# A change to a kernel

A Trainium2 kernel in Tile. Each change is traced through the code before it is run; then its result is given, and at the end why.

## The inputs

From the reference program:

~~~python
D_MODEL = 2048
BATCH = 1
SEQ = 512
DEPTH = 1
CHUNK = 64
Q_BLOCK = 128
EPS = 1e-6
SB_HEADS = 8
SB_HEAD_DIM = 128
SB_WIDTH = SB_HEADS * SB_HEAD_DIM
MLA_HEADS = 8
MLA_NOPE_DIM = 128
MLA_ROPE_DIM = 64
MLA_QK_DIM = MLA_NOPE_DIM + MLA_ROPE_DIM
MLA_V_DIM = 128
MLA_WIDTH = MLA_HEADS * MLA_V_DIM
Q_LORA_RANK = 512
KV_LORA_RANK = 256
ROPE_THETA = 10000.0
D_MIX = SB_WIDTH + MLA_WIDTH
IN_SPLITS = (SB_WIDTH, SB_WIDTH, SB_WIDTH, SB_WIDTH,
             Q_LORA_RANK, KV_LORA_RANK, MLA_ROPE_DIM, MLA_WIDTH)
D_IN = sum(IN_SPLITS)
kernel_name = 'hybrid_stickbreak_mla_block'
_drawn_inputs = setup_inputs
def setup_inputs(seed: int = 0) -> dict:
    key = jax.random.key(seed)
    ks = jax.random.split(key, 12)
    f32 = jnp.float32
    x = jax.random.normal(ks[0], (BATCH, SEQ, D_MODEL), f32)
    positions = jnp.broadcast_to(jnp.arange(SEQ, dtype=jnp.int32)[None, :], (BATCH, SEQ))
    pre_norm_w = 1.0 + 0.05 * jax.random.normal(ks[1], (DEPTH, D_MODEL), f32)
    w_in = jax.random.normal(ks[2], (DEPTH, D_MODEL, D_IN), f32) * D_MODEL ** -0.5
    q_norm_w = 1.0 + 0.05 * jax.random.normal(ks[3], (DEPTH, Q_LORA_RANK), f32)
    w_q_up = jax.random.normal(ks[4], (DEPTH, Q_LORA_RANK, MLA_HEADS * MLA_QK_DIM), f32) * Q_LORA_RANK ** -0.5
    kv_norm_w = 1.0 + 0.05 * jax.random.normal(ks[5], (DEPTH, KV_LORA_RANK), f32)
    w_kv_up = jax.random.normal(ks[6], (DEPTH, KV_LORA_RANK, MLA_HEADS * (MLA_NOPE_DIM + MLA_V_DIM)), f32) * KV_LORA_RANK ** -0.5
    w_out = jax.random.normal(ks[7], (DEPTH, D_MIX, D_MODEL), f32) * D_MIX ** -0.5
    post_norm_w = 1.0 + 0.05 * jax.random.normal(ks[8], (DEPTH, D_MODEL), f32)
    return {'x': x, 'positions': positions, 'pre_norm_w': pre_norm_w, 'w_in': w_in,
            'q_norm_w': q_norm_w, 'w_q_up': w_q_up, 'kv_norm_w': kv_norm_w, 'w_kv_up': w_kv_up,
            'w_out': w_out, 'post_norm_w': post_norm_w}
def setup_inputs(seed=0):
    import zlib
    import numpy as np
    out = dict(_drawn_inputs(seed))
    spreads = {}
    factors = {'q_norm_w': 8.0, 'kv_norm_w': 5.421}
    for name, (base, spread) in spreads.items():
        noise = np.random.default_rng([zlib.crc32(name.encode()), seed]).standard_normal(out[name].shape)
        drawn = base * np.exp(spread * noise) if base else spread * noise
        out[name] = __import__('jax').numpy.asarray(drawn.astype(out[name].dtype))
    for name, factor in factors.items():
        out[name] = (out[name] * factor).astype(out[name].dtype)
    return out
~~~

## The kernel

This version passes the check below. Lines that stand in the diff are not repeated here, as marked.

~~~python
import math
from contextlib import ExitStack
import numpy as np
import concourse.bass as bass
import concourse.tile as tile
from concourse import mybir
from concourse._compat import with_exitstack
F32 = mybir.dt.float32
F32R = mybir.dt.float32r
BF16 = mybir.dt.bfloat16
I32 = mybir.dt.int32
AF = mybir.ActivationFunctionType
ALU = mybir.AluOpType
AX = mybir.AxisListType
PSUM = bass.MemoryType.PSUM
P = 128
S = 512
D = 2048
NK = D // P
NB = S // P
H = 8
EPS = 1e-6
NEG = -1.0e30
SB_SCALE = 1.0 / math.sqrt(128.0)
MLA_SCALE = 1.0 / math.sqrt(192.0)
# ... lines 26 to 32 stand in the diff
    m, e = math.frexp(v)
    return math.ldexp(float(round(math.ldexp(m, n))), e - n)
def _parts(v, widths):
    out = []
    for n in widths:
        c = _bits(v, n)
        out.append(c)
        v -= c
    out.append(v)
    return out
@with_exitstack
def block(ctx: ExitStack, tc: tile.TileContext, a: dict):
# ... lines 45 to 62 stand in the diff
            dve.tensor_tensor(out=lo, in0=src, in1=hi.bitcast(F32), op=ALU.subtract)
        else:
            act.activation(out=hi, in_=src, func=AF.Copy, scale=scale)
            dve.scalar_tensor_tensor(out=lo, in0=src, scalar=scale, in1=hi.bitcast(F32), op0=ALU.mult, op1=ALU.subtract)
    def weights(src, n):
        raw = ring.tile([P, 1024], F32, tag="raw", name="raw", bufs=N_RAW)
        nc.sync.dma_start(out=raw[:, :n], in_=src)
        hi = ring.tile([P, 1024], F32R, tag="whi", name="whi", bufs=N_HI)
# ... lines 71 to 83 stand in the diff
        hi, lo = g(f"hh{k}", F32R), g(f"hl{k}", F32R)
# ... lines 85 to 103 stand in the diff
            for j in range(8):
# ... lines 105 to 129 stand in the diff
    rq_pos = const.tile([P, NB], F32, name="rq_pos")
# ... lines 131 to 239 stand in the diff
    def latent_t(cs, r, nchunk, w, name):
        for b in range(NB):
# ... lines 242 to 280 stand in the diff
    def rounded(src, scale, name):
        t = sm(name)
        dve.tensor_scalar(out=t, in0=src, scalar1=scale, scalar2=MAGIC, op0=ALU.mult, op1=ALU.add)
        dve.tensor_scalar(out=t, in0=t, scalar1=-MAGIC, scalar2=None, op0=ALU.add)
        return t
# ... lines 286 to 293 stand in the diff
        dve.tensor_tensor(out=t, in0=t, in1=w, op=ALU.subtract)
# ... lines 295 to 300 stand in the diff
    mid = rounded(ang, 2.0 ** -8, "mid")
# ... lines 302 to 311 stand in the diff
    dve.tensor_scalar(out=ang, in0=ang, scalar1=SIN_MAX, scalar2=-SIN_MAX, op0=ALU.min, op1=ALU.max)
    sin = sm("sin")
    act.activation(out=sin, in_=ang, func=AF.Sin)
    neg = sm("neg")
    dve.tensor_scalar(out=neg, in0=ang, scalar1=-1.0, scalar2=None, op0=ALU.mult)
    dve.tensor_tensor(out=ang, in0=ang, in1=neg, op=ALU.max)
    dve.tensor_scalar(out=ang, in0=ang, scalar1=-1.0, scalar2=math.pi / 2, op0=ALU.mult, op1=ALU.add)
    cos = sm("cos")
    act.activation(out=cos, in_=ang, func=AF.Sin)
    tabs = {}
    for nm, s in (("k", 1.0), ("q", MLA_SCALE)):
        ct = const.tile([P, NB, 2, 32], F32, name="cos_" + nm)
        st = const.tile([P, NB, 2, 32], F32, name="sin_" + nm)
        cv, sv = cos.rearrange("p (b f) -> p b f", b=NB), sin.rearrange("p (b f) -> p b f", b=NB)
        for half in range(2):
# ... lines 327 to 334 stand in the diff
        w = small.tile([P, 2, 32], F32, tag="kro", name="krw", bufs=4)
        dve.tensor_tensor(out=u, in0=x, in1=ct[:, b], op=ALU.mult)
        dve.tensor_tensor(out=w, in0=x[:, ::-1, :], in1=st[:, b], op=ALU.mult)
        dve.tensor_tensor(out=u, in0=u, in1=w, op=ALU.add)
        u = u.rearrange("p s f -> p (s f)")
        st_h = small.tile([P, 2, 64], F32R, tag="krh", name="krh", bufs=2)
        st_l = small.tile([P, 2, 64], F32R, tag="krh", name="krl", bufs=2)
        for i in range(2):
            split(st_h[:, i], st_l[:, i], u)
        pe.transpose(tokens(ktp[0], b), st_h.rearrange("p s f -> p (s f)"), ident_r)
        pe.transpose(tokens(ktp[1], b), st_l.rearrange("p s f -> p (s f)"), ident_r)
# ... lines 346 to 490 stand in the diff
    x, pos = np.asarray(x)[0], np.asarray(positions)[0]
    w = np.asarray(w_in)[0].reshape(NK, P, -1)
    wq, wkv = np.asarray(w_q_up)[0].reshape(4, P, H, 192), np.asarray(w_kv_up)[0].reshape(2, P, H, 256)
    cols = []
    for h in range(H):
        cols += [h * P, 1024 + h * P, 3072 + h * P]
    cols += [4928 + h * P for h in range(H)]
    w_t = np.stack([w[:, :, o:o + P].reshape(2, 8, P, P).transpose(0, 2, 1, 3).reshape(2, P, 1024) for o in cols])
    def grouped(o, n):
        return w[:, :, o:o + n].reshape(8, 2, P, n).transpose(0, 2, 1, 3).reshape(8, P, 2 * n)
    w_head = np.concatenate([
        wq[..., :128].transpose(2, 1, 0, 3).reshape(H, P, 512),
        wkv[..., :128].transpose(2, 1, 0, 3).reshape(H, P, 256),
    ], axis=2)
    return {
        "xt": c(x.T.reshape(NK, P, S)),
        "x": c(x),
        "pos": c(pos.reshape(NB, P).T),
        "pre_w": c(np.asarray(pre_norm_w)[0].reshape(NK, P).T),
        "q_w": c(np.asarray(q_norm_w)[0].reshape(4, P).T),
        "kv_w": c(np.asarray(kv_norm_w)[0].reshape(2, P).T),
        "post_w": c(np.asarray(post_norm_w)),
        "w_t": c(w_t),
# ... lines 514 to 523 stand in the diff
    import concourse.bacc as bacc
    from concourse.bass_utils import run_bass_kernel_spmd
    arrays = _layout(**inputs)
    nc = bacc.Bacc("TRN2", target_bir_lowering=False, num_devices=1)
    aps = {n: nc.dram_tensor("in_" + n, v.shape, mybir.dt.from_np(v.dtype), kind="ExternalInput").ap() for n, v in arrays.items()}
    aps["out"] = nc.dram_tensor("out_0", (S, D), F32, kind="ExternalOutput").ap()
    with tile.TileContext(nc) as tc:
        block(tc, aps)
    r = run_bass_kernel_spmd(nc, [{"in_" + n: v for n, v in arrays.items()}], core_ids=[0])
    return r.results[0]["out_0"].reshape(1, S, D)
~~~

## The check

Each version is built for the chip and then run in the instruction-level simulator with its race detector on. The run must end, and the outputs must be finite and agree with the reference within bounds. A version can fail by a data race, a semaphore race, a deadlock, NaN or inf, wrong values, a read of memory that it has not written, or a refusal by the build. The simulator fills memory that was never written with NaN and refuses most reads of bytes that still belong to an earlier tile. Tile gives a tile its slot at its first write; tiles of one tag take their slots in the order in which the code first writes them, while other ready work may be reordered; a deadlock over slots is found when the kernel is built.

## Change 1, to the kernel above

~~~diff
--- before.py
+++ after.py
@@ -26,7 +26,7 @@
 MAGIC = 12582912.0
 TWO_PI = 2.0 * math.pi
 SIN_MAX = 3.1415925
-N_SLOTS = 77
+SLOTS = {"g": 46, "q4": 4, "row": 6, "tr": 4, "t": 4, "gt": 2, "mv": 4, "qrt": 4}
 N_RAW = 3
 N_HI = 3
 def _bits(v, n):
@@ -45,18 +45,26 @@
     nc = tc.nc
     act, dve, pool, pe = nc.scalar, nc.vector, nc.gpsimd, nc.tensor
     const = ctx.enter_context(tc.tile_pool(name="const", bufs=1))
-    gen = ctx.enter_context(tc.tile_pool(name="gen", bufs=N_SLOTS))
+    gen = ctx.enter_context(tc.tile_pool(name="gen", bufs=1))
+    dram = ctx.enter_context(tc.tile_pool(name="dram", bufs=1, space=bass.MemoryType.DRAM))
     ring = ctx.enter_context(tc.tile_pool(name="ring", bufs=N_RAW))
-    small = ctx.enter_context(tc.tile_pool(name="small", bufs=8))
+    small = ctx.enter_context(tc.tile_pool(name="small", bufs=4))
     tiny = ctx.enter_context(tc.tile_pool(name="tiny", bufs=16))
-    psp = ctx.enter_context(tc.tile_pool(name="psp", bufs=4, space=PSUM))
-    psa = ctx.enter_context(tc.tile_pool(name="psa", bufs=4, space=PSUM))
-    def g(name, dt=F32):
-        return gen.tile([P, S], dt, tag="g", name=name)
+    psum = ctx.enter_context(tc.tile_pool(name="psum", bufs=4, space=PSUM))
+    def g(name, dt=F32, tag="g"):
+        return gen.tile([P, S], dt, tag=tag, name=name, bufs=SLOTS[tag])
     def bank(name, dt=F32):
-        return psp.tile([P, S], dt, tag="ps", name=name)
-    def abank(name, dt=F32):
-        return psa.tile([P, S], dt, tag="at", name=name)
+        return psum.tile([P, S], dt, tag="ps", name=name, bufs=4)
+    def zbank(name, dt=F32):
+        return psum.tile([P, S], dt, tag="z", name=name, bufs=2)
+    def tbank(name, dt=F32):
+        return psum.tile([P, S], dt, tag="t", name=name, bufs=2)
+    def sm(name):
+        return g(name, tag="row")[:, :P]
+    def tn(name, n=1):
+        return tiny.tile([P, n], F32, tag="tiny", name=name)
+    def tokens(t, b):
+        return t[:, b * P:(b + 1) * P]
     def split(hi, lo, src, scale=None):
         if scale is None:
             act.copy(out=hi, in_=src)
@@ -71,13 +79,49 @@
         lo = ring.tile([P, 1024], F32R, tag="wlo", name="wlo", bufs=N_HI)
         split(hi[:, :n], lo[:, :n], raw[:, :n])
         return hi, lo
+    def small_weights(src, n):
+        raw = ring.tile([P, 768], F32, tag="mraw", name="mraw", bufs=1)
+        nc.sync.dma_start(out=raw[:, :n], in_=src)
+        hi = ring.tile([P, 768], F32R, tag="mhi", name="mhi", bufs=1)
+        lo = ring.tile([P, 768], F32R, tag="mlo", name="mlo", bufs=1)
+        split(hi[:, :n], lo[:, :n], raw[:, :n])
+        return hi, lo
     def mm3(out, sth, stl, mvh, mvl, first, last):
         pe.matmul(out=out, lhsT=sth, rhs=mvh, start=first, stop=False)
         pe.matmul(out=out, lhsT=sth, rhs=mvl, start=False, stop=False)
         pe.matmul(out=out, lhsT=stl, rhs=mvh, start=False, stop=last)
     pre_w = const.tile([P, NK], F32, name="pre_w")
     nc.sync.dma_start(out=pre_w, in_=a["pre_w"])
+    mhalf = const.tile([P, 8], F32, name="mhalf")
+    pool.memset(mhalf, -0.5)
+    zero = const.tile([P, 1], F32, name="zero")
+    pool.memset(zero, 0.0)
+    warm = tn("warm")
+    act.activation(out=warm, in_=zero, func=AF.Square)
+    ones = const.tile([P, P], F32, name="ones")
+    pool.memset(ones, 1.0)
+    ident = const.tile([P, P], F32, name="ident")
+    pool.affine_select(out=ident, in_=ones, compare_op=ALU.is_equal, fill=0.0, base=0, pattern=[[-1, P]], channel_multiplier=1)
+    ident_r = const.tile([P, P], F32R, name="ident_r")
+    ident_b = const.tile([P, P], BF16, name="ident_b")
+    zeros = sm("zeros")
+    pool.memset(zeros, 0.0)
+    m_sb32 = sm("m_sb32")
+    pool.affine_select(out=m_sb32, in_=zeros, compare_op=ALU.is_gt, fill=NEG, base=0, pattern=[[-1, P]], channel_multiplier=1)
+    m_sb = const.tile([P, P], BF16, name="m_sb")
+    m_mla = const.tile([P, P], BF16, name="m_mla")
+    pool.memset(m_mla, 0.0)
+    pool.memset(m_mla[:64, 64:], NEG)
+    rstd_bc = const.tile([P, S], F32, name="rstd_bc")
+    def rms_factor(name, ss, n, cols):
+        m = tn(name + "_m", cols)
+        dve.tensor_scalar(out=m, in0=ss, scalar1=1.0 / n, scalar2=EPS, op0=ALU.mult, op1=ALU.add)
+        r = const.tile([P, cols], F32, name=name)
+        pool.tensor_tensor(out=r, in0=m, in1=mhalf[:, :cols], op=ALU.pow)
+        return r
     hh, hl = [], []
+    ssx = const.tile([P, NB, 4], F32, name="ssx")
+    x_pieces = [(b, i) for b in range(NB) for i in range(4)]
     def load_h(k):
         xk = g(f"xt{k}")
         nc.sync.dma_start(out=xk, in_=a["xt"][k])
@@ -85,19 +129,27 @@
         split(hi, lo, xk, scale=pre_w[:, k:k + 1])
         hh.append(hi)
         hl.append(lo)
-    def tokens(t, b):
-        return t[:, b * P:(b + 1) * P]
-    def group_proj(pieces, width, per, banks, with_h=False):
-        for i, src in enumerate(pieces):
-            if with_h:
-                for k in range(i * per, (i + 1) * per):
+    def square_x(n):
+        for b, i in x_pieces[:n]:
+            xx = g(f"xs{b}_{i}")
+            nc.sync.dma_start(out=xx, in_=a["x"][b * P:(b + 1) * P, i * S:(i + 1) * S])
+            act.activation(out=xx, in_=xx, func=AF.Square, accum_out=ssx[:, b, i:i + 1])
+        del x_pieces[:n]
+    def group_proj(src, width, banks, first=False):
+        cuts = [(0, 1), (1, 2)] if first else [(0, 2)]
+        cuts += [(k, k + 2) for k in range(2, NK, 2)]
+        for k0, k1 in cuts:
+            if first:
+                for k in range(k0, k1):
                     load_h(k)
-            wh, wl = weights(src, per * width)
-            for j in range(per):
-                k = i * per + j
-                c = slice(j * width, (j + 1) * width)
+            i, o = k0 // 2, (k0 % 2) * width
+            wh, wl = weights(src[i, :, o:o + (k1 - k0) * width], (k1 - k0) * width)
+            for k in range(k0, k1):
+                c = slice((k - k0) * width, (k - k0 + 1) * width)
                 for b in range(NB):
                     mm3(banks[b][:, :width], tokens(hh[k], b), tokens(hl[k], b), wh[:, c], wl[:, c], k == 0, k == NK - 1)
+            if first and k0 >= 2:
+                square_x(3)
     def column_proj(t, out):
         for half in range(2):
             wh, wl = weights(a["w_t"][t, half], 1024)
@@ -105,25 +157,8 @@
                 k = half * 8 + j
                 c = slice(j * P, (j + 1) * P)
                 mm3(out, wh[:, c], wl[:, c], hh[k], hl[k], k == 0, k == NK - 1)
-    def values(grp, with_h=False):
-        banks = [bank(f"v{grp}_{b}") for b in range(NB)]
-        group_proj([a["w_v"][grp, i] for i in range(8)], S, 2, banks, with_h)
-        return banks
-    def rms_factor(name, ss, n, cols):
-        m = tiny.tile([P, cols], F32, tag="tiny", name=name + "_m")
-        dve.tensor_scalar(out=m, in0=ss, scalar1=1.0 / n, scalar2=EPS, op0=ALU.mult, op1=ALU.add)
-        r = const.tile([P, cols], F32, name=name)
-        pool.tensor_tensor(out=r, in0=m, in1=mhalf[:, :cols], op=ALU.pow)
-        return r
-    vbanks = values(0, with_h=True)
-    mhalf = const.tile([P, 8], F32, name="mhalf")
-    pool.memset(mhalf, -0.5)
-    ssx = const.tile([P, NB, 4], F32, name="ssx")
-    for b in range(NB):
-        for i in range(4):
-            xx = g(f"xs{b}_{i}")
-            nc.sync.dma_start(out=xx, in_=a["x"][b * P:(b + 1) * P, i * S:(i + 1) * S])
-            act.activation(out=xx, in_=xx, func=AF.Square, accum_out=ssx[:, b, i:i + 1])
+    cq_banks = [bank(f"cq{b}") for b in range(NB)]
+    group_proj(a["w_cq"], 512, cq_banks, first=True)
     ss = const.tile([P, NB], F32, name="ss")
     dve.tensor_reduce(out=ss, in_=ssx, axis=AX.X, op=ALU.add)
     rstd = rms_factor("rstd", ss, D, NB)
@@ -131,109 +166,20 @@
     dve.tensor_scalar(out=rq_pos, in0=rstd, scalar1=SB_SCALE, scalar2=None, op0=ALU.mult)
     rq_neg = const.tile([P, NB], F32, name="rq_neg")
     dve.tensor_scalar(out=rq_neg, in0=rstd, scalar1=-SB_SCALE, scalar2=None, op0=ALU.mult)
-    def split_values(banks, grp):
-        out = []
-        for b in range(NB):
-            hi, lo = g(f"vh{grp}_{b}", F32R), g(f"vl{grp}_{b}", F32R)
-            split(hi, lo, banks[b], scale=rstd[:, b:b + 1])
-            out.append((hi, lo))
-        return out
-    ones = const.tile([P, P], F32, name="ones")
-    pool.memset(ones, 1.0)
-    ident = const.tile([P, P], F32, name="ident")
-    pool.affine_select(out=ident, in_=ones, compare_op=ALU.is_equal, fill=0.0, base=0, pattern=[[-1, P]], channel_multiplier=1)
-    ident_r = const.tile([P, P], F32R, name="ident_r")
     dve.tensor_copy(out=ident_r, in_=ident)
-    ident_b = const.tile([P, P], BF16, name="ident_b")
     dve.tensor_copy(out=ident_b, in_=ident)
-    zero = const.tile([P, 1], F32, name="zero")
-    pool.memset(zero, 0.0)
-    zeros = const.tile([P, P], F32, name="zeros")
-    pool.memset(zeros, 0.0)
-    m_sb32 = small.tile([P, P], F32, tag="small", name="m_sb32")
-    pool.affine_select(out=m_sb32, in_=zeros, compare_op=ALU.is_gt, fill=NEG, base=0, pattern=[[-1, P]], channel_multiplier=1)
-    m_sb = const.tile([P, P], BF16, name="m_sb")
     dve.tensor_copy(out=m_sb, in_=m_sb32)
-    m_mla = const.tile([P, P], BF16, name="m_mla")
-    pool.memset(m_mla, 0.0)
-    pool.memset(m_mla[:64, 64:], NEG)
-    rb_ps = abank("rb_ps")
-    for b in range(NB):
-        dg = small.tile([P, P], F32, tag="small", name="dg")
-        dve.tensor_scalar(out=dg, in0=ident, scalar1=rstd[:, b:b + 1], scalar2=None, op0=ALU.mult)
-        pe.matmul(out=tokens(rb_ps, b), lhsT=ones, rhs=dg, start=True, stop=True)
-    rstd_bc = const.tile([P, S], F32, name="rstd_bc")
-    act.copy(out=rstd_bc, in_=rb_ps)
-    v_sb = split_values(vbanks, 0)
-    def gate(t, tagname):
-        ps = bank("gps")
-        column_proj(t, ps)
-        gr = g(tagname)
-        dve.tensor_tensor(out=gr, in0=ps, in1=rstd_bc, op=ALU.mult)
-        sg = g("sg")
-        act.activation(out=sg, in_=gr, func=AF.Sigmoid)
-        dve.tensor_tensor(out=gr, in0=gr, in1=sg, op=ALU.mult)
-        return gr
-    def weighted_values(rows, vals, c0, gt, out):
-        av = abank("av")
-        for j in range(NB):
-            lo_col = min(j, 2) * P
-            tp = abank("tp")
-            for b in range(j, NB):
-                pe.transpose(tokens(tp, b), rows[b][:, j * P:(j + 1) * P], ident)
-            th, tl = g("th", F32R), g("tl", F32R)
-            if j == NB - 1:
-                pool.memset(tokens(th, 2).bitcast(F32), 0.0)
-                pool.memset(tokens(tl, 2).bitcast(F32), 0.0)
-            split(th[:, j * P:], tl[:, j * P:], tp[:, j * P:])
-            vh, vl = vals[j]
-            mm3(av[:, lo_col:], vh[:, c0:c0 + P], vl[:, c0:c0 + P], th[:, lo_col:], tl[:, lo_col:], j == 0, j == NB - 1)
-        dve.tensor_tensor(out=out, in0=av, in1=gt, op=ALU.mult)
-    mixed = []
-    def sb_head(h):
-        qp, kp = bank("qp"), bank("kp")
-        column_proj(h * 3, qp)
-        qh, ql = g("qh", F32R), g("ql", F32R)
-        split(qh, ql, qp)
-        column_proj(h * 3 + 1, kp)
-        kr = g("kr")
-        dve.tensor_tensor(out=kr, in0=kp, in1=rstd_bc, op=ALU.mult)
-        kh, kl = g("kh", F32R), g("kl", F32R)
-        split(kh, kl, kr)
-        gt = gate(h * 3 + 2, "gt")
-        rows = []
-        for b in range(NB):
-            n = (b + 1) * P
-            w = max(n, 256)
-            z = abank("z")
-            mm3(z[:, :w], tokens(qh, b), tokens(ql, b), kh[:, :w], kl[:, :w], True, False)
-            pe.matmul(out=z[:, n - P:n], lhsT=ident_b, rhs=m_sb, start=False, stop=True)
-            keep, beta, prod = g("keep"), g("beta"), g("prod")
-            act.activation(out=keep[:, :n], in_=z[:, :n], func=AF.Sigmoid, scale=rq_neg[:, b:b + 1])
-            act.activation(out=beta[:, :n], in_=z[:, :n], func=AF.Sigmoid, scale=rq_pos[:, b:b + 1])
-            dve.tensor_tensor_scan(out=prod[:, :n][:, ::-1], data0=keep[:, :n][:, ::-1], data1=zero.broadcast_to([P, n]),
-                                   initial=1.0, op0=ALU.mult, op1=ALU.add)
-            dve.tensor_tensor(out=beta[:, :n - 1], in0=beta[:, :n - 1], in1=prod[:, 1:n], op=ALU.mult)
-            rows.append(beta)
-        out = g("mix")
-        weighted_values(rows, v_sb, (h % 4) * P, gt, out)
-        mixed.append(out)
-    for h in range(4):
-        sb_head(h)
-    v_sb = split_values(values(1), 1)
-    for h in range(4, H):
-        sb_head(h)
     q_w = const.tile([P, 4], F32, name="q_w")
     nc.sync.dma_start(out=q_w, in_=a["q_w"])
     kv_w = const.tile([P, 2], F32, name="kv_w")
     nc.sync.dma_start(out=kv_w, in_=a["kv_w"])
-    def latent(banks, n, name):
+    def latent(banks, n, width, name):
         ssl = const.tile([P, NB], F32, name=name + "ss")
         cs = []
         for b in range(NB):
             c = g(f"{name}{b}")
-            dve.tensor_scalar(out=c, in0=banks[b], scalar1=rstd[:, b:b + 1], scalar2=None, op0=ALU.mult)
-            junk = g("junk")
+            dve.tensor_scalar(out=c[:, :width], in0=banks[b][:, :width], scalar1=rstd[:, b:b + 1], scalar2=None, op0=ALU.mult)
+            junk = g("junk", tag="tr")
             act.activation(out=junk[:, :n], in_=c[:, :n], func=AF.Square, accum_out=ssl[:, b:b + 1])
             cs.append(c)
         return cs, ssl
@@ -242,39 +188,29 @@
             dve.tensor_scalar(out=cs[b][:, :nchunk * P], in0=cs[b][:, :nchunk * P], scalar1=r[:, b:b + 1], scalar2=None, op0=ALU.mult)
         out = []
         for c in range(nchunk):
-            tp = abank("tpc")
+            tp = tbank("tpc") if name == "ckvt" else bank("tpc")
             for b in range(NB):
                 pe.transpose(tokens(tp, b), cs[b][:, c * P:(c + 1) * P], ident)
             hi, lo = g(f"{name}h{c}", F32R), g(f"{name}l{c}", F32R)
             split(hi, lo, tp, scale=w[:, c:c + 1])
             out.append((hi, lo))
         return out
-    banks = [bank(f"cq{b}") for b in range(NB)]
-    group_proj([a["w_cq"][i] for i in range(8)], 512, 2, banks)
-    cqs, ssq = latent(banks, 512, "cq")
+    cqs, ssq = latent(cq_banks, 512, 512, "cq")
     cq = latent_t(cqs, rms_factor("rcq", ssq, 512, NB), 4, q_w, "cqt")
-    banks = [bank(f"ckv{b}") for b in range(NB)]
-    group_proj([a["w_ckv"][i] for i in range(8)], 320, 2, banks)
-    def narrow(banks, n):
-        ssl = const.tile([P, NB], F32, name="kvss")
-        cs = []
-        for b in range(NB):
-            c = g(f"ckvs{b}")
-            dve.tensor_scalar(out=c[:, :320], in0=banks[b][:, :320], scalar1=rstd[:, b:b + 1], scalar2=None, op0=ALU.mult)
-            junk = g("junk")
-            act.activation(out=junk[:, :n], in_=c[:, :n], func=AF.Square, accum_out=ssl[:, b:b + 1])
-            cs.append(c)
-        return cs, ssl
-    ckvs, sskv = narrow(banks, 256)
-    ckv = latent_t(ckvs, rms_factor("rckv", sskv, 256, NB), 2, kv_w, "ckvt")
+    kv_banks = [zbank("ckv") for _ in range(2)] + [tbank("ckv") for _ in range(2)]
+    group_proj(a["w_ckv"], 320, kv_banks)
+    rb_ps = bank("rb_ps")
+    for b in range(NB):
+        dg = sm("dg")
+        dve.tensor_scalar(out=dg, in0=ident, scalar1=rstd[:, b:b + 1], scalar2=None, op0=ALU.mult)
+        pe.matmul(out=tokens(rb_ps, b), lhsT=ones, rhs=dg, start=True, stop=True)
+    act.copy(out=rstd_bc, in_=rb_ps)
     pos_i = tiny.tile([P, NB], I32, tag="tinyi", name="pos_i", bufs=1)
     nc.sync.dma_start(out=pos_i, in_=a["pos"])
-    pos = tiny.tile([P, NB], F32, tag="tiny", name="pos")
+    pos = tn("pos", NB)
     dve.tensor_copy(out=pos, in_=pos_i)
-    freq = const.tile([P, 32], F32, name="freq")
+    freq = sm("freq")[:, :32]
     nc.sync.dma_start(out=freq, in_=a["freq"])
-    def sm(name):
-        return small.tile([P, P], F32, tag="small", name=name)
     ang = sm("ang")
     for b in range(NB):
         dve.tensor_scalar(out=ang[:, b * 32:(b + 1) * 32], in0=freq, scalar1=pos[:, b:b + 1], scalar2=None, op0=ALU.mult)
@@ -286,8 +222,7 @@
     def fma(out, x, c, y):
         dve.scalar_tensor_tensor(out=out, in0=x, scalar=c, in1=y, op0=ALU.mult, op1=ALU.add)
     def turns(n, unit, name):
-        c = math.fmod(unit / TWO_PI, 1.0)
-        c1, c2, c3 = _parts(c, (12, 12))
+        c1, c2, c3 = _parts(math.fmod(unit / TWO_PI, 1.0), (12, 12))
         t = sm(name)
         dve.tensor_scalar(out=t, in0=n, scalar1=c1, scalar2=None, op0=ALU.mult)
         w = rounded(t, 1.0, name + "w")
@@ -295,6 +230,10 @@
         fma(t, n, c2, t)
         fma(t, n, c3, t)
         return t
+    def reduced(r, name):
+        w = rounded(r, 1.0 / TWO_PI, name)
+        for p_ in _parts(TWO_PI, (12, 12)):
+            fma(r, w, -p_, r)
     big = rounded(ang, 2.0 ** -20, "big")
     fma(ang, big, -2.0 ** 20, ang)
     f1 = turns(big, 2.0 ** 20, "f1")
@@ -302,10 +241,6 @@
     fma(ang, mid, -2.0 ** 8, ang)
     f2 = turns(mid, 2.0 ** 8, "f2")
     dve.tensor_tensor(out=f1, in0=f1, in1=f2, op=ALU.add)
-    def reduced(r, name):
-        w = rounded(r, 1.0 / TWO_PI, name)
-        for p_ in _parts(TWO_PI, (12, 12)):
-            fma(r, w, -p_, r)
     reduced(ang, "w1")
     fma(ang, f1, TWO_PI, ang)
     reduced(ang, "w2")
@@ -327,8 +262,9 @@
             dve.tensor_scalar(out=ct[:, :, half, :], in0=cv, scalar1=s, scalar2=None, op0=ALU.mult)
             dve.tensor_scalar(out=st[:, :, half, :], in0=sv, scalar1=s if half else -s, scalar2=None, op0=ALU.mult)
         tabs[nm] = (ct, st)
+    ckvs, sskv = latent(kv_banks, 256, 320, "ckv")
     ct, st = tabs["k"]
-    ktp = [abank("ktp", F32R) for _ in range(2)]
+    ktp = [zbank("ktp", F32R) for _ in range(2)]
     for b in range(NB):
         x = ckvs[b][:, 256:320].rearrange("p (s f) -> p s f", s=2)
         u = small.tile([P, 2, 32], F32, tag="kro", name="kru", bufs=4)
@@ -346,145 +282,246 @@
     krh, krl = g("krth", F32R), g("krtl", F32R)
     act.copy(out=krh, in_=ktp[0].bitcast(F32))
     act.copy(out=krl, in_=ktp[1].bitcast(F32))
-    mgate = [gate(24 + h, "mg") for h in range(H)]
-    ct, st = tabs["q"]
-    wr = [weights(a["w_qr"][i], 1024) for i in range(2)]
-    qst = []
-    for b in range(NB):
-        ps = bank("qrp")
+    ckv = latent_t(ckvs, rms_factor("rckv", sskv, 256, NB), 2, kv_w, "ckvt")
+    def gate(t, name):
+        ps = bank("gps")
+        column_proj(t, ps)
+        gr = g(name, tag="gt")
+        dve.tensor_tensor(out=gr, in0=ps, in1=rstd_bc, op=ALU.mult)
+        sg = g("sg", tag="tr")
+        act.activation(out=sg, in_=gr, func=AF.Sigmoid)
+        dve.tensor_tensor(out=gr, in0=gr, in1=sg, op=ALU.mult)
+        return gr
+    def row_tiles(name):
+        t0, t1, t2 = (g(name, tag="row") for _ in range(3))
+        return [t0[:, 384:], t1[:, :256], t0[:, :384], t2]
+    def weighted_values(rows, vals, c0, gt):
+        av = tbank("av")
+        for j in range(NB):
+            lo_col = min(j, 2) * P
+            tp = tbank("tp")
+            for b in range(j, NB):
+                pe.transpose(tokens(tp, b), rows[b][:, j * P:(j + 1) * P], ident)
+            th, tl = g("th", F32R, "t"), g("tl", F32R, "t")
+            if j == NB - 1:
+                pool.memset(tokens(th, 2).bitcast(F32), 0.0)
+                pool.memset(tokens(tl, 2).bitcast(F32), 0.0)
+            split(th[:, j * P:], tl[:, j * P:], tp[:, j * P:])
+            vh, vl = vals[j]
+            mm3(av[:, lo_col:], vh[:, c0:c0 + P], vl[:, c0:c0 + P], th[:, lo_col:], tl[:, lo_col:], j == 0, j == NB - 1)
+        out = g("mix", tag="tr")
+        dve.tensor_tensor(out=out, in0=av, in1=gt, op=ALU.mult)
+        return out
+    def put_aside(i, t):
+        pool.dma_start(out=mixed[i], in_=t)
+    def rotary_queries(grp):
+        ct, st = tabs["q"]
+        shape = [P, 4, 2, 32]
+        ws = [small_weights(a["w_qr"][grp, :, i * 512:(i + 1) * 512], 512) for i in range(2)]
+        stacks = []
+        ps = [zbank("qrp") for _ in range(2)]
         for c in range(4):
-            wh, wl = wr[c // 2]
-            s_ = slice((c % 2) * S, (c % 2 + 1) * S)
-            mm3(ps, tokens(cq[c][0], b), tokens(cq[c][1], b), wh[:, s_], wl[:, s_], c == 0, c == 3)
-        x = ps.rearrange("p (h s f) -> p h s f", h=H, s=2)
-        u, w = g("qru"), g("qrw")
-        u4, w4 = (t.rearrange("p (h s f) -> p h s f", h=H, s=2) for t in (u, w))
-        shape = [P, H, 2, 32]
-        dve.tensor_tensor(out=u4, in0=x, in1=ct[:, b].unsqueeze(1).broadcast_to(shape), op=ALU.mult)
-        dve.tensor_tensor(out=w4, in0=x[:, :, ::-1, :], in1=st[:, b].unsqueeze(1).broadcast_to(shape), op=ALU.mult)
-        dve.tensor_tensor(out=u, in0=u, in1=w, op=ALU.add)
-        u3 = u.rearrange("p (h f) -> p h f", h=H)
-        halves = []
-        for i in range(2):
-            q2 = g("qst", F32R)
+            wh, wl = ws[c // 2]
+            s_ = slice((c % 2) * 256, (c % 2 + 1) * 256)
+            for b in range(NB):
+                o = ps[b // 2][:, (b % 2) * 256:(b % 2 + 1) * 256]
+                st_ = c == 0 and b % 2 == 0
+                ch, cl = tokens(cq[c][0], b), tokens(cq[c][1], b)
+                pe.matmul(out=o, lhsT=ch, rhs=wh[:, s_], start=st_, stop=False, skip_group_check=True)
+                pe.matmul(out=o, lhsT=ch, rhs=wl[:, s_], start=False, stop=False, skip_group_check=True)
+                pe.matmul(out=o, lhsT=cl, rhs=wh[:, s_], start=False, stop=c == 3, skip_group_check=True)
+        for b in range(NB):
+            x = ps[b // 2][:, (b % 2) * 256:(b % 2 + 1) * 256].rearrange("p (h s f) -> p h s f", h=4, s=2)
+            uw = g("qru", tag="tr")
+            u4, w4 = (uw[:, i * 256:(i + 1) * 256].rearrange("p (h s f) -> p h s f", h=4, s=2) for i in range(2))
+            dve.tensor_tensor(out=u4, in0=x, in1=ct[:, b].unsqueeze(1).broadcast_to(shape), op=ALU.mult)
+            dve.tensor_tensor(out=w4, in0=x[:, :, ::-1, :], in1=st[:, b].unsqueeze(1).broadcast_to(shape), op=ALU.mult)
+            dve.tensor_tensor(out=uw[:, :256], in0=uw[:, :256], in1=uw[:, 256:], op=ALU.add)
+            u3 = uw[:, :256].rearrange("p (h f) -> p h f", h=4)
+            q2 = g("qst", F32R, "row")
             q4 = q2.rearrange("p (h s f) -> p h s f", h=4, s=2)
-            split(q4[:, :, 0, :], q4[:, :, 1, :], u3[:, i * 4:(i + 1) * 4, :])
-            halves.append(q2)
-        qst.append(halves)
-    qrt = []
-    for h in range(H):
-        tp = abank("qtp", F32R)
-        for b in range(NB):
-            pe.transpose(tokens(tp, b), qst[b][h // 4][:, (h % 4) * P:(h % 4 + 1) * P], ident_r)
-        t = g("qrt", F32R)
-        act.copy(out=t, in_=tp.bitcast(F32))
-        qrt.append(t)
-    def mla_values(grp):
-        wh, wl = weights(a["w_kvv"][grp], 1024)
+            split(q4[:, :, 0, :], q4[:, :, 1, :], u3)
+            stacks.append(q2)
         out = []
-        for b in range(NB):
-            ps = bank("mv")
+        for h in range(4):
+            tp = tbank("qtp", F32R)
+            for b in range(NB):
+                pe.transpose(tokens(tp, b), tokens(stacks[b], h), ident_r)
+            t = g("qrt", F32R, "qrt")
+            act.copy(out=t, in_=tp.bitcast(F32))
+            out.append(t)
+        return out
+    def mla_values(pair):
+        wh, wl = small_weights(a["w_kvv"][pair], 512)
+        out = []
+        for b in range(NB):
+            ps = zbank("mv")
             for c in range(2):
-                s_ = slice(c * S, (c + 1) * S)
-                mm3(ps, tokens(ckv[c][0], b), tokens(ckv[c][1], b), wh[:, s_], wl[:, s_], c == 0, c == 1)
-            hi, lo = g("mvh", F32R), g("mvl", F32R)
-            split(hi, lo, ps)
-            out.append((hi, lo))
+                s_ = slice(c * 256, (c + 1) * 256)
+                mm3(ps[:, :256], tokens(ckv[c][0], b), tokens(ckv[c][1], b), wh[:, s_], wl[:, s_], c == 0, c == 1)
+            v = g("mv", F32R, "mv")
+            split(v[:, :256], v[:, 256:], ps[:, :256])
+            out.append((v[:, :256], v[:, 256:]))
         return out
-    def mla_head(h, vals):
-        wh, wl = weights(a["w_head"][h], 768)
-        qp, kp = bank("mqp"), bank("mkp")
+    def mla_scores(h, qr):
+        wh, wl = small_weights(a["w_head"][h], 768)
+        qp, kp = zbank("mqp"), zbank("mkp")
         for c in range(4):
             s_ = slice(c * P, (c + 1) * P)
             mm3(qp, wh[:, s_], wl[:, s_], cq[c][0], cq[c][1], c == 0, c == 3)
-        qh, ql = g("mqh", F32R), g("mql", F32R)
+        qh, ql = g("mqh", F32R, "q4"), g("mql", F32R, "q4")
         split(qh, ql, qp, scale=MLA_SCALE)
         for c in range(2):
             s_ = slice(512 + c * P, 512 + (c + 1) * P)
             mm3(kp, wh[:, s_], wl[:, s_], ckv[c][0], ckv[c][1], c == 0, c == 1)
-        kh, kl = g("mkh", F32R), g("mkl", F32R)
+        kh, kl = g("mkh", F32R, "q4"), g("mkl", F32R, "q4")
         split(kh, kl, kp)
-        rows = []
+        rows = row_tiles("p")
         for b in range(NB):
             n = (b + 1) * P
             w = max(n, 256)
-            z = abank("mz")
+            z = zbank("mz")
             mm3(z[:, :w], tokens(qh, b), tokens(ql, b), kh[:, :w], kl[:, :w], True, False)
-            pe.matmul(out=z[:, :w], lhsT=tokens(qrt[h], b), rhs=krh[:, :w], start=False, stop=False)
-            pe.matmul(out=z[:, :w], lhsT=tokens(qrt[h], b), rhs=krl[:, :w], start=False, stop=False)
+            pe.matmul(out=z[:, :w], lhsT=tokens(qr, b), rhs=krh[:, :w], start=False, stop=False)
+            pe.matmul(out=z[:, :w], lhsT=tokens(qr, b), rhs=krl[:, :w], start=False, stop=False)
             pe.matmul(out=z[:, n - P:n], lhsT=ident_b, rhs=m_mla, start=False, stop=True)
-            nm = tiny.tile([P, 1], F32, tag="tiny", name="nm")
+            nm = tn("nm")
             dve.tensor_reduce(out=nm, in_=z[:, :n], axis=AX.X, op=ALU.max, negate=True)
-            p_ = g("p")
-            sm_ = tiny.tile([P, 1], F32, tag="tiny", name="sm")
-            act.activation(out=p_[:, :n], in_=z[:, :n], func=AF.Exp, bias=nm, accum_out=sm_)
-            ri = tiny.tile([P, 1], F32, tag="tiny", name="ri")
+            p_ = rows[b]
+            sm_ = tn("sm")
+            act.activation(out=p_, in_=z[:, :n], func=AF.Exp, bias=nm, accum_out=sm_)
+            ri = tn("ri")
             dve.reciprocal(out=ri, in_=sm_)
-            dve.tensor_scalar(out=p_[:, :n], in0=p_[:, :n], scalar1=ri, scalar2=None, op0=ALU.mult)
-            rows.append(p_)
-        out = g("mix")
-        weighted_values(rows, vals, (h % 4) * P, mgate[h], out)
-        mixed.append(out)
-    msplit = []
-    def split_mixed(i):
-        hi, lo = g(f"mxh{i}", F32R), g(f"mxl{i}", F32R)
-        split(hi, lo, mixed[i])
-        msplit.append((hi, lo))
+            dve.tensor_scalar(out=p_, in0=p_, scalar1=ri, scalar2=None, op0=ALU.mult)
+        return rows
+    mixed = [dram.tile([P, S], F32, name=f"mixed{i}") for i in range(2 * H)]
+    rows, gates, vals = {}, {}, {}
+    def mla_finish(h):
+        put_aside(H + h, weighted_values(rows[h], vals[h // 2], (h % 2) * P, gates[h]))
     for h in range(H):
         if h % 4 == 0:
-            mv = mla_values(h // 4)
-        mla_head(h, mv)
-    for i in range(2 * H):
-        split_mixed(i)
+            qrs = rotary_queries(h // 4)
+        rows[h] = mla_scores(h, qrs[h % 4])
+        if h:
+            mla_finish(h - 1)
+        if h % 2 == 0:
+            vals[h // 2] = mla_values(h // 2)
+        gates[h] = gate(24 + h, "mg")
+    mla_finish(H - 1)
+    def sb_values(grp):
+        banks = [bank(f"v{grp}_{b}") for b in range(NB)]
+        group_proj(a["w_v"][grp], S, banks)
+        out = []
+        for b in range(NB):
+            hi, lo = g(f"vh{grp}_{b}", F32R), g(f"vl{grp}_{b}", F32R)
+            split(hi, lo, banks[b], scale=rstd[:, b:b + 1])
+            out.append((hi, lo))
+        return out
+    def sb_head(h, vals):
+        qp = bank("qp")
+        column_proj(h * 3, qp)
+        qh, ql = g("qh", F32R, "q4"), g("ql", F32R, "q4")
+        split(qh, ql, qp)
+        kp = bank("kp")
+        column_proj(h * 3 + 1, kp)
+        kr = g("kr", tag="tr")
+        dve.tensor_tensor(out=kr, in0=kp, in1=rstd_bc, op=ALU.mult)
+        kh, kl = g("kh", F32R, "q4"), g("kl", F32R, "q4")
+        split(kh, kl, kr)
+        rows = row_tiles("beta")
+        for b in range(NB):
+            n = (b + 1) * P
+            w = max(n, 256)
+            z = zbank("z")
+            mm3(z[:, :w], tokens(qh, b), tokens(ql, b), kh[:, :w], kl[:, :w], True, False)
+            pe.matmul(out=z[:, n - P:n], lhsT=ident_b, rhs=m_sb, start=False, stop=True)
+            keep, prod, beta = g("keep", tag="tr"), g("prod", tag="tr"), rows[b]
+            act.activation(out=keep[:, :n], in_=z[:, :n], func=AF.Sigmoid, scale=rq_neg[:, b:b + 1])
+            act.activation(out=beta, in_=z[:, :n], func=AF.Sigmoid, scale=rq_pos[:, b:b + 1])
+            dve.tensor_tensor_scan(out=prod[:, :n][:, ::-1], data0=keep[:, :n][:, ::-1], data1=zero.broadcast_to([P, n]),
+                                   initial=1.0, op0=ALU.mult, op1=ALU.add)
+            dve.tensor_tensor(out=beta[:, :n - 1], in0=beta[:, :n - 1], in1=prod[:, 1:n], op=ALU.mult)
+        gt = gate(h * 3 + 2, "gt")
+        out = weighted_values(rows, vals, (h % 4) * P, gt)
+        if h == H - 1:
+            return out
+        put_aside(h, out)
+    for h in range(H):
+        if h % 4 == 0:
+            v_sb = sb_values(h // 4)
+        last_mixed = sb_head(h, v_sb)
+    order = list(range(H, 2 * H)) + list(range(H))
+    msplit = []
+    for i in order:
+        hi, lo = g(f"mxh{i}", F32R), g(f"mxl{i}", F32R)
+        if i == H - 1:
+            mx = last_mixed
+        else:
+            mx = g("mx", tag="q4")
+            pool.dma_start(out=mx, in_=mixed[i])
+        split(hi, lo, mx)
+        msplit.append((hi, lo))
     ssy = [const.tile([P, 4], F32, name=f"ssy{b}") for b in range(NB)]
     ypw = [[None] * 4 for _ in range(NB)]
+    y_tags = iter(["q4"] * 4 + ["row"] * 6 + ["gt"] * 2 + ["tr"] * 4)
     def out_piece(gi, b, ps, pw):
-        junk = g("junk")
+        junk = zbank("junk")
         act.activation(out=junk, in_=ps, func=AF.Square, accum_out=ssy[b][:, gi:gi + 1])
-        y = g(f"y{b}")
+        y = g(f"y{b}", tag=next(y_tags))
         dve.tensor_tensor(out=y, in0=ps, in1=pw, op=ALU.mult)
         ypw[b][gi] = y
+    def out_mm(ps, b, c, wh, wl):
+        mh, ml = msplit[c]
+        mm3(ps, tokens(mh, b), tokens(ml, b), wh, wl, c == 0, c == 15)
+    w_tags = iter(["t"] * 4 + ["mv"] * 4 + ["g"] * 14)
     for gi in range(4):
-        pw = g("pw")
+        pw = g("pw", tag="tr")
         nc.sync.dma_start(out=pw, in_=a["post_w"][0:1, gi * S:(gi + 1) * S].broadcast_to([P, S]))
         if gi < 3:
             banks = [bank(f"y{b}") for b in range(NB)]
             for i in range(8):
                 wh, wl = weights(a["w_o"][gi, i], 1024)
                 for j in range(2):
-                    c = i * 2 + j
                     s_ = slice(j * S, (j + 1) * S)
                     for b in range(NB):
-                        mh, ml = msplit[c]
-                        mm3(banks[b], tokens(mh, b), tokens(ml, b), wh[:, s_], wl[:, s_], c == 0, c == 15)
+                        out_mm(banks[b], b, i * 2 + j, wh[:, s_], wl[:, s_])
             for b in range(NB):
                 out_piece(gi, b, banks[b], pw)
-        else:
-            ws = []
-            for i in range(8):
-                raw = ring.tile([P, 1024], F32, tag="raw", name="raw", bufs=N_RAW)
-                nc.sync.dma_start(out=raw, in_=a["w_o"][gi, i])
+            continue
+        ws = []
+        for i in range(8):
+            if i < N_HI:
+                wh, wl = weights(a["w_o"][gi, i], 1024)
+                ws += [(wh[:, :S], wl[:, :S]), (wh[:, S:], wl[:, S:])]
+                continue
+            raw = ring.tile([P, 1024], F32, tag="raw", name="raw", bufs=N_RAW)
+            nc.sync.dma_start(out=raw, in_=a["w_o"][gi, i])
+            for j in range(2):
+                hi, lo = g("woh", F32R, next(w_tags)), g("wol", F32R, next(w_tags))
+                split(hi, lo, raw[:, j * S:(j + 1) * S])
+                ws.append((hi, lo))
+        for b in range(NB):
+            xs = []
+            for i in range(2):
+                if b % 2:
+                    xr = [g("xr", tag="qrt"), g("xr", tag="qrt")]
+                else:
+                    xr = ring.tile([P, 1024], F32, tag="raw", name="xr", bufs=N_RAW)
+                    xr = [xr[:, :S], xr[:, S:]]
                 for j in range(2):
-                    hi, lo = g("woh", F32R), g("wol", F32R)
-                    split(hi, lo, raw[:, j * S:(j + 1) * S])
-                    ws.append((hi, lo))
-            for b in range(NB):
-                ps = bank(f"y{b}")
-                for c in range(16):
-                    mh, ml = msplit[c]
-                    mm3(ps, tokens(mh, b), tokens(ml, b), ws[c][0], ws[c][1], c == 0, c == 15)
-                out_piece(gi, b, ps, pw)
-                xs = []
-                for i in range(4):
-                    xr = g("xr")
-                    nc.sync.dma_start(out=xr, in_=a["x"][b * P:(b + 1) * P, i * S:(i + 1) * S])
-                    xs.append(xr)
-                st_ = tiny.tile([P, 1], F32, tag="tiny", name="sst")
-                dve.tensor_reduce(out=st_, in_=ssy[b], axis=AX.X, op=ALU.add)
-                r2 = rms_factor(f"r2_{b}", st_, D, 1)
-                for i in range(4):
-                    dve.scalar_tensor_tensor(out=xs[i], in0=ypw[b][i], scalar=r2, in1=xs[i], op0=ALU.mult, op1=ALU.add)
-                    nc.sync.dma_start(out=a["out"][b * P:(b + 1) * P, i * S:(i + 1) * S], in_=xs[i])
+                    nc.sync.dma_start(out=xr[j], in_=a["x"][b * P:(b + 1) * P, (2 * i + j) * S:(2 * i + j + 1) * S])
+                xs += xr
+            ps = bank(f"y{b}")
+            for c in range(16):
+                out_mm(ps, b, c, *ws[c])
+            out_piece(gi, b, ps, pw)
+            st_ = tn("sst")
+            dve.tensor_reduce(out=st_, in_=ssy[b], axis=AX.X, op=ALU.add)
+            r2 = rms_factor(f"r2_{b}", st_, D, 1)
+            for i in range(4):
+                o = xs[i]
+                dve.scalar_tensor_tensor(out=o, in0=ypw[b][i], scalar=r2, in1=o, op0=ALU.mult, op1=ALU.add)
+                nc.sync.dma_start(out=a["out"][b * P:(b + 1) * P, i * S:(i + 1) * S], in_=o)
 def _layout(x, positions, pre_norm_w, w_in, q_norm_w, w_q_up, kv_norm_w, w_kv_up, w_out, post_norm_w):
     def c(v):
         return np.ascontiguousarray(v)
@@ -514,10 +551,10 @@
         "w_v": c(np.stack([grouped(2048, 512), grouped(2560, 512)])),
         "w_cq": c(grouped(4096, 512)),
         "w_ckv": c(grouped(4608, 320)),
-        "w_qr": c(wq[..., 128:].reshape(2, 2, P, 512).transpose(0, 2, 1, 3).reshape(2, P, 1024)),
+        "w_qr": c(wq[..., 128:].reshape(4, P, 2, 256).transpose(2, 1, 0, 3).reshape(2, P, 1024)),
         "w_head": c(w_head),
-        "w_kvv": c(wkv[..., 128:].reshape(2, P, 2, 512).transpose(2, 1, 0, 3).reshape(2, P, 1024)),
-        "w_o": c(np.asarray(w_out)[0].reshape(8, 2, P, 4, 512).transpose(3, 0, 2, 1, 4).reshape(4, 8, P, 1024)),
+        "w_kvv": c(wkv[..., 128:].reshape(2, P, 4, 256).transpose(2, 1, 0, 3).reshape(4, P, 512)),
+        "w_o": c(np.roll(np.asarray(w_out)[0], 1024, axis=0).reshape(8, 2, P, 4, 512).transpose(3, 0, 2, 1, 4).reshape(4, 8, P, 1024)),
         "freq": c(np.broadcast_to(np.float32(10000.0) ** (-np.arange(0, 64, 2, dtype=np.float32) / np.float32(64)), (P, 32))),
     }
 def kernel(**inputs):
~~~

### Trace

1. Hunks, in order.
- Constants: `N_SLOTS = 77` becomes `SLOTS`, with g 46, q4 4, row 6, tr 4, t 4, gt 2, mv 4, qrt 4.
- Pools: `gen` takes per-tag bufs. A `dram` pool is added and `small` shrinks to 4. PSUM is now `ps` 4, `z` 2, `t` 2. `sm` moves to tag `row`.
- Helpers and constants: `small_weights` (tags `mraw`, `mhi`, `mlo`, one slot each) is added, and the masks and `rms_factor` move earlier.
- Projection: `group_proj` is recut, interleaves `square_x`, and the first projection is now `w_cq`.
- Latents: `latent` serves both paths. ckv uses two `z` and two `t` banks, and `latent_t` uses `tbank` for ckvt.
- Trigonometry: same arithmetic, with temporaries in `row`.
- MLA: now runs before SB. `row_tiles` packs four rows in three tiles, rotary queries are made per group of four heads, `mla_finish(h-1)` comes after `mla_scores(h)`, and results go to DRAM `mixed`.
- SB: heads follow, with `last_mixed` kept on chip.
- Output: `y_tags` and `w_tags` reuse freed tags, and `xr` goes to `raw` or `qrt`.
- Layout: `w_qr`, `w_kvv` and `w_o` are reshaped.

2. SBUF space.
- `gen`: 46+4+6+4+4+2+4+4 = 74 slots × 2048 = 151552 bytes.
- `ring`: 9 × 4096 + 3 × 3072 = 46080.
- `small`: 4×256 + 2×512 = 2048.
- `tiny`: about 544.
- `const`: four tables 4096, `rstd_bc` 2048, three fp32 squares 1536, three bf16 squares 768, and small ones about 770, so about 9220.

The total is about 209440. The Trainium skill's SBUF page gives about 208 KiB usable, that is 212992, so it fits. PSUM is 4+2+2 = 8 banks, exactly the 8 there are.

3. First projection. With `first`, the cuts are (0,1), (1,2), (2,4), ..., (14,16). For k0=1, `i, o = 0, 512` and the slice is 512:1024, which is the second chunk of group 0. For k0=14, i=7, o=0, width 1024. `square_x(3)` runs for the seven cuts with k0 ≥ 2, giving 21 calls' worth. Only 16 pieces exist, and slicing past the end is harmless, so all 16 columns of `ssx` are written before the `tensor_reduce`.

4. Can tag `g` hold the latents? `hh` and `hl` take 32. The cq rows take 4 and cqt takes 8, for 44. The cq rows then go, leaving 40. ckv rows make 44, and `krth`/`krtl` make 46. Then `ckvth0` needs a slot while the ckv rows wait for chunk 1. Chunk 1's transposes write the second `t` bank and need no g slot: `tp = tbank("tpc") if name == "ckvt"`. They can run while the split waits, and afterwards the 4 rows free, leaving 42, and 4 more make 46. It closes exactly.

5. Trigonometry in six `row` slots. The worst point is `turns(mid, ...)`: `ang`, `f1`, `mid`, `f2`, `f2w` make 5. `freq` dies once `ang` is formed. Later `ang`, `sin`, `neg`, `cos` make at most 4. `m_sb32` is released by the copy to `m_sb`. This closes.

6. Rotary query accumulation. Each z bank holds two 256-column groups. `st_ = c == 0 and b % 2 == 0` starts only on the first matmul in the bank. By the Trainium skill's PSUM page, that clears the whole bank's written bits, so b=1's first matmul overwrites its own columns and later ones add. b=0 is issued before b=1 on the same engine, and matmuls run in order. Values are sound.

7. Row widths. `row_tiles` returns `t0[:, 384:]` (128), `t1[:, :256]`, `t0[:, :384]` and `t2` (512), matching n = 128, 256, 384, 512. The parts of t0 do not overlap. One head holds three `row` slots.

8. `row` over the MLA loop. At h=0, `rotary_queries(0)` writes four `qst` tiles from `q2 = g("qst", F32R, "row")`. No head's rows are live, so 4 of 6 suffice. Heads 1 to 3: `mla_scores(h)` takes three while `rows[h-1]` holds three, making 6, and `mla_finish(h-1)` frees three. At the end of h=3, `mla_finish(2)` is done and `rows[3]` holds three.

9. h=4. The first statement is `qrs = rotary_queries(h // 4)`. `rows[3]` is still unread: its reader `mla_finish(3)` comes after `mla_scores(4, ...)`. The four stacks need 3+4 = 7 slots against `"row": 6`. Stacks 0, 1, 2 get slots and stack 3 does not.

10. Can a stack be released early? A stack b is read by `pe.transpose(tokens(tp, b), tokens(stacks[b], h), ident_r)` for all four h. Each h uses a new `tbank("qtp")` from two `t` banks, and a bank is evacuated by `act.copy(out=t, in_=tp.bitcast(F32))` only after all four b, including b=3. Thus qtp0 and qtp1 can receive blocks 0, 1, 2 and then both stay held. h=2 gets no bank, so stacks 0 to 2 keep their last readers pending.

11. Can `rows[3]` be released early by reordering? Its readers are the transposes in `weighted_values`, writing `tp = tbank("tp")` in the same tag `t`. First writes of one tag follow code order, and these come after all four `qtp` tiles of group 1. They therefore need qtp0 to qtp3 to have taken slots, so qtp0 and qtp1 must be evacuated first, which needs stack 3. The ring closes: stack 3 waits for a `row` slot of `rows[3]`, `rows[3]` waits for a `t` bank, and the `t` bank waits for stack 3. At h=0 this ring does not exist, since no rows were live.

12. Is any slot of `rows[3]` dead already? t0 carries rows 0 and 2, t1 row 1 and t2 row 3. All four are transposed in `for b in range(j, NB)`, the first at j=0. None is free.

13. Remaining places, briefly.
- SB values: 32 + 8 in `g`, and the second group finds 6 free, then head 3 releases the rest.
- Output: `msplit` 32 plus 12 weight tiles make 44 of 46. The 20 tags drawn stay within 22. `y` draws 16 tags; in `tr`, `pw` plus y0 to y2 make 4, and y0 is freed before y3.
- `np.roll` by 1024 puts the MLA rows first, as `order` does.

No second fault appears.

14. Weighing. Values, space and access rules hold where traced. The slot ring at h=4 depends on no timing: 3+4 tiles against 6 `row` slots, with the release behind tag `t`. The forecast is a deadlock over slots, found when the kernel is built, before anything runs.

Verdict before the run: it deadlocks (chance of passing: 5 in 100).

### Result

The version deadlocked.

~~~text
DeadlockException: Deadlock detected!
Tile qtp_2112 (needed by I-2113, InstMatmult from kernel.py::349) is waiting for a slot of tag 't' of pool 'psum' (bufs=2); all of that tag's slots are held by qtp_2098, qtp_2105.
Tile qst_2095 (needed by I-2096, InstTensorCopy from kernel.py::70) is waiting for a slot of tag 'row' of pool 'gen' (bufs=6); all of that tag's slots are held by p_1835, p_1836, p_1837, qst_2074, qst_2081, qst_2088.
Tile mraw_2586 (needed by I-2587, InstDMACopy from kernel.py::84) is waiting for a slot of tag 'mraw' (without tag= or offset=, a tile's tag is its name) of pool 'ring' (bufs=1); all of that tag's slots are held by mraw_2379.
Tile mz_2191 (needed by I-2192, InstMatmult from kernel.py::90) is waiting for a slot of tag 'z' of pool 'psum' (bufs=2); all of that tag's slots are held by mz_2163, mz_2177.
Tile mhi_2381 (needed by I-2383, InstTensorCopy from kernel.py::70) is waiting for a slot of tag 'mhi' (without tag= or offset=, a tile's tag is its name) of pool 'ring' (bufs=1); all of that tag's slots are held by mhi_2269.
Tile mg_2581 (needed by I-2582, InstTensorTensor from kernel.py::290) is waiting for a slot of tag 'gt' of pool 'gen' (bufs=2); all of that tag's slots are held by mg_2003, mg_2374.
Tile v0_1_3095 (needed by I-3107, InstMatmult from kernel.py::90) is waiting for a slot of tag 'ps' of pool 'psum' (bufs=4); all of that tag's slots are held by gps_2520, gps_2773, gps_2980, v0_0_3094.
Tile whi_3190 (needed by I-3192, InstTensorCopy from kernel.py::70) is waiting for a slot of tag 'whi' (without tag= or offset=, a tile's tag is its name) of pool 'ring' (bufs=3); all of that tag's slots are held by whi_3100, whi_3130, whi_3160.
Tile raw_3278 (needed by I-3279, InstDMACopy from kernel.py::77) is waiting for a slot of tag 'raw' (without tag= or offset=, a tile's tag is its name) of pool 'ring' (bufs=3); all of that tag's slots are held by raw_3188, raw_3218, raw_3248.
[cut]
~~~

## Trying a fix

Steps 9 to 11 found this ring: `qst_2095` waits in `row` behind `p_1835`, `p_1836`, `p_1837` and three stacks, while `qtp_2112` waits in `t` behind `qtp_2098` and `qtp_2105`. Group 1 must start after `mla_finish(3)`. The message is cut.

~~~diff
--- before.py
+++ after.py
@@ -401,7 +401,9 @@
     for h in range(H):
         if h % 4 == 0:
+            if h:
+                mla_finish(h - 1)
             qrs = rotary_queries(h // 4)
         rows[h] = mla_scores(h, qrs[h % 4])
-        if h:
+        if h % 4:
             mla_finish(h - 1)
         if h % 2 == 0:
~~~

At h=4, `mla_finish(3)` now precedes the stacks, so `rows[3]` can leave its three `row` slots without any `qtp` tile. Four stacks then need at most 4 of 6 slots. Each head is still finished once, before `vals` and `gates` are renewed, and no space is added. The remaining risk is a fault hidden in the SB or output phase, where the recounted `g`, `tr` and `q4` slots close. Chance of passing: 85 in 100.

The patched version passed the check.

The run confirms that the patched version builds and gives right values, though it was not run on a chip. The patch cures the fault. It gives up the overlap written at `h=4`, where `mla_scores(4)` came before `mla_finish(3)`. "Group 1 must start after `mla_finish(3)`" is too strong: a seventh `row` slot would break the ring too, by the count. No printed place needs the same mend.

## Why change 1 failed

The deciding rule comes from the check's description: tiles of one tag are first written in code order. A reader whose output bank comes later in tag `t` therefore cannot free its `row` slots ahead of group 1's `qtp` tiles.

Before the change, all `qrt` tiles were made ahead of the MLA head loop, when no head's rows were live, and stacks and rows drew on one tag of 77 slots.

On a chip. The build stops while the instructions are being ordered, so no program exists and nothing reaches a chip.

The trace in hindsight. Steps 9 to 12 decided it and hold: seven `row` tiles against six, with the release of `rows[3]` queued behind tag `t`. The recounts hold too: 74 `gen` slots make 151552 bytes, the PSUM tags make 8 banks, and `w_tags` draws 20 of 22. The failure settled only the slot cycle. The patched version keeps the lines of steps 6 and 13 and passed, so the bank-wide start and the output tags were exercised there. The pass shows that the pools fit, but does not confirm the estimated total byte by byte. No deciding step rested on left-out lines.

To carry over. When a helper called inside a software-pipelined loop shares a slot tag with tiles held over from the previous trip, count both sets at every trip where it is called, not only the first. Then check whether the held tiles' readers need a tag, such as a PSUM bank, that the helper claims earlier in code order.
